# A change to a kernel

A Trainium2 kernel in raw Bass. Each change is traced through the code before it is run; then its result is given, and at the end why.

## The inputs

From the reference program:

~~~python
D_MODEL = 2048
BATCH = 1
SEQ = 512
DEPTH = 2
DEC_BATCH = 8
DEC_SEQ = 1
PAST_LEN = 2048
PAGE_SIZE = 128
HEAD_DIM = 128
H_A = D_MODEL // (2 * HEAD_DIM)
G_A = 2
R_A = H_A // G_A
CMP_BLOCK = 32
CMP_HID = 256
SEL_BLOCK = 64
N_SEL = 16
WINDOW = 512
H_B = D_MODEL // (2 * HEAD_DIM)
G_B = 2
R_B = H_B // G_B
H_IDX = 16
D_IDX = 128
TOPK_MAX = 256
D_CONV = D_MODEL
CONV_W = 3
N_BUCKETS = 32
REL_MAX_DIST = 1024
Q_BLOCK = 128
RMS_EPS = 1e-6
NEG = -1e30
SEL_FORCE = 1e4
N_ATT = (DEPTH + 1) // 2
N_CONV = DEPTH // 2
ATT_SPLIT = (H_A * HEAD_DIM,) + (G_A * HEAD_DIM,) * 6 + (3 * H_A, H_A * HEAD_DIM, H_B * HEAD_DIM, G_B * HEAD_DIM, G_B * HEAD_DIM, H_IDX * D_IDX, H_IDX, D_IDX, H_B * HEAD_DIM)
P_ATT = sum(ATT_SPLIT)
D_ATT_OUT = (H_A + H_B) * HEAD_DIM
kernel_name = 'hybrid_nsa_dsa_shortconv_decoder_step'
~~~

The reference program's inputs, by name, type and shape:

~~~text
x_prompt: float32 [1, 512, 2048]
x_sample: float32 [8, 1, 2048]
cache_nsa_cmp_k: float32 [1, 160, 128, 2, 128]
cache_nsa_cmp_v: float32 [1, 160, 128, 2, 128]
cache_nsa_slc_k: float32 [1, 160, 128, 2, 128]
cache_nsa_slc_v: float32 [1, 160, 128, 2, 128]
state_nsa_win_k: float32 [1, 8, 512, 2, 128]
state_nsa_win_v: float32 [1, 8, 512, 2, 128]
cache_dsa_k: float32 [1, 160, 128, 2, 128]
cache_dsa_v: float32 [1, 160, 128, 2, 128]
cache_dsa_idx_k: float32 [1, 160, 128, 128]
state_conv: float32 [1, 8, 2, 2048]
page_table: int32 [8, 16]
c_prompt: float32 [1, 2048]
c_sample: float32 [8, 2048]
w_ada: float32 [2, 2048, 6144]
b_ada: float32 [2, 6144]
norm_g: float32 [2, 2048]
rel_bias: float32 [32, 16]
w_in_att: float32 [1, 2048, 8360]
w_out_att: float32 [1, 2048, 2048]
cmp_pe_k: float32 [1, 32, 128]
cmp_w1_k: float32 [1, 4096, 256]
cmp_w2_k: float32 [1, 256, 128]
cmp_pe_v: float32 [1, 32, 128]
cmp_w1_v: float32 [1, 4096, 256]
cmp_w2_v: float32 [1, 256, 128]
w_in_conv: float32 [1, 2048, 8192]
conv_w: float32 [1, 3, 2048]
conv_b: float32 [1, 2048]
w_out_conv: float32 [1, 2048, 2048]
final_norm_g: float32 [2048]
~~~

## The kernel

This version passes the check below. Parts that the changes do not touch are left out, as marked.

~~~python
from contextlib import ExitStack, contextmanager
import concourse.bass as bass
from concourse import mybir
F32 = mybir.dt.float32
F32R = mybir.dt.float32r
I32 = mybir.dt.int32
ALU = mybir.AluOpType
ACT = mybir.ActivationFunctionType
AX = mybir.AxisListType.X
P = 128
D = 2048
KT = D // P
T = 512
TT = T // P
NS = 8
# ... lines 16 to 18 left out
G = 2
NH = 8
NI = 16
PAST = 2048
PG = 16
# ... lines 24 to 35 left out
QA, KC, VC, KS, VS, KW, VW, ZA, QB, KB, VB, QI, KI, ZB, GW = 0, 8, 10, 12, 14, 16, 18, 20, 28, 36, 38, 40, 56, 57, 65
# ... lines 37 to 51 left out
class Kernel:
# ... lines 53 to 55 left out
        self.psum = ctx.enter_context(nc.psum_tensor("psum", [P, 8, 512], F32))
    def sb(self, name, shape, dt=F32, ctx=None):
        return (ctx or self.ctx).enter_context(self.nc.sbuf_tensor(name, shape, dt))
    def sem(self, name):
        handle = self.nc.alloc_semaphore(name=f"{name}_{self.stages}")
        if self.stages:
            self.stage_sems.append(handle)
# ... lines 63 to 81 left out
        return self.nc.dram_tensor(name, shape, F32, kind="Internal").ap()
class Split:
    def __init__(self, k, entry=None, turns=1):
# ... lines 85 to 87 left out
        self.high, self.used = k.sem("sp_high"), k.sem("sp_used")
    def hi(self, act, s, j=0):
        k, n = self.k, self.entry(s)
        act.wait_ge(k.w_in[n % 4], j * (16 * self.turns) + 16 * (n // 4 + 1))
        act.wait_ge(self.used, j * 4 + (s + 1))
# ... lines 93 to 97 left out
    def matmuls(self, pe, s, j, banks, ready=None):
# ... lines 99 to 101 left out
        for kt in range(KT):
# ... lines 103 to 107 left out
        mm.then_inc(self.used, 1)
    def part(self, pe, s, banks, kts, ready):
# ... lines 110 to 113 left out
        for kt in kts:
# ... lines 115 to 118 left out
        if kts[-1] == KT - 1:
            mm.then_inc(self.used, 1)
    def pair(self, pe, s, banks, ready):
        k = self.k
        for step in range(KT + 4):
            for i, kt in ((0, step), (1, step - 4)):
# ... lines 125 to 136 left out
                if kt == KT - 1:
                    mm.then_inc(self.used, 1)
# ... lines 139 to 143 left out
class Ada:
    def __init__(self, k, ctx, bank, tag):
        self.k, self.bank = k, bank
        self.rows_kept, self.turned, self.kept = (k.sem(f"ada_{n}") for n in ("rows_kept", "turned", "kept"))
# ... lines 148 to 151 left out
    def slot(self, pe, n, q, c, j=0, turns=0):
        k = self.k
        if q == 0:
            pe.wait_ge(self.rows_kept, j + (c + 1))
        pe.wait_ge(k.w_in[n % 4], j * (16 * turns) + 16 * (n // 4 + 1))
        for a in range(4):
            mm = pe.matmul(k.psum[32 * a:32 * a + 32, self.bank, :], k.c32[:, q * 4 + a, :], k.w[:, n % 4, a * 512:(a + 1) * 512], start=(q == 0), stop=(q == 3))
        mm.then_inc(k.w_free[n % 4], 1)
    def keep_rows(self, act, n, c, j=0, turns=0):
        act.wait_ge(self.k.w_free[n % 4], j * turns + (n // 4 + 1))
        act.wait_ge(self.turned, j + (c + 1))
        act.activation(self.rows[:, :], self.k.psum[:, self.bank, :], ACT.Copy).then_inc(self.rows_kept, 1)
    def turn(self, pe, c, j=0):
        k = self.k
        pe.wait_ge(self.rows_kept, j + (c + 2))
        pe.wait_ge(self.kept, j + (c + 1))
# ... lines 168 to 170 left out
    def add_bias(self, dve, at, c, j=0):
        k = self.k
        dve.wait_ge(self.turned, j + (c + 2))
        dve.tensor_tensor(k.adaT[:, at, :], k.psum[:, self.bank + 1, 0:4 * C9].rearrange("p (f c) -> p f c", c=C9), k.vT[:, at].unsqueeze(2).broadcast_to([P, 4, C9]), ALU.add).then_inc(self.kept, 1)
class Norm:
    def __init__(self, k, layer, ctx, hp=None, buffers=None):
        self.k, self.layer, self.hp = k, layer, hp
        self.at, self.steps = 48 * layer, 0
# ... lines 179 to 203 left out
    def then(self, ins):
# ... lines 205 to 207 left out
    def stats(self, dve, count=KT + 2, bank=0):
        k, step, then = self.k, self.step, self.then
# ... lines 210 to 215 left out
        dve.wait_ge(step, then(dve.reciprocal(t[:, :], rs[:, :])))
        dve.wait_ge(step, then(dve.tensor_tensor(rs[:, :], t[:, :], t[:, :], ALU.mult)))
        dve.wait_ge(step, then(dve.tensor_tensor(rs[:, :], rs[:, :], v[:, :], ALU.mult)))
        dve.wait_ge(step, then(dve.tensor_scalar(rs[:, :], rs[:, :], -0.5, 1.5, ALU.mult, ALU.add)))
        dve.wait_ge(step, then(dve.tensor_tensor(rs[:, :], rs[:, :], t[:, :], ALU.mult)))
# ... lines 221 to 225 left out
    def sample_rows(self, dve, kts):
        k, step, then, n = self.k, self.step, self.then, kts.stop - kts.start
        hs = self.hs[:, kts, :]
        dve.wait_ge(step, then(dve.tensor_tensor(hs, k.xT[:, kts, T:TC], self.rs[:, T:TC].unsqueeze(1).broadcast_to([P, n, NS]), ALU.mult)))
        dve.wait_ge(step, then(dve.tensor_tensor(hs, hs, self.ab[:, kts, 1:C9], ALU.mult)))
        dve.tensor_tensor(hs, hs, k.adaT[:, self.at + kts.start:self.at + kts.stop, 1:C9], ALU.add).then_inc(self.scaled, 1)
    def group(self, dve, g):
        k, hp, hs = self.k, self.hp, self.hs
        kts = slice(4 * g, 4 * g + 4)
        dve.wait_ge(self.step, self.then(self.scales(dve, kts)))
# ... lines 236 to 255 left out
def stage_front(k):
    nc, ps = k.nc, k.psum
# ... lines 258 to 261 left out
    with ExitStack() as ctx:
# ... lines 263 to 271 left out
        with nc.Block() as block:
            @block.sync
            def _(sp):
                def slot(n):
                    m, q = divmod(n, 4)
                    load_weights(k, sp, front_entry(n), k.i["w_ada"][0, q * 512:(q + 1) * 512, m % 2 * D + m // 2 * 512:m % 2 * D + m // 2 * 512 + 512])
# ... lines 278 to 302 left out
            def _(pe):
                ada.start(pe)
                pe.sem_inc(norm.sum_mm, 2)
                pe.sem_inc(sp_.used, 2)
# ... lines 307 to 312 left out
                pe.transpose(ps[:, 7, 96:208], vecs[:, :], k.ident[0:112, 0:112]).then_inc(vec_turned, 1)
# ... lines 314 to 385 left out
            def _(dve):
# ... lines 387 to 400 left out
                for g in range(4):
                    for m in {1: (4,), 2: (5,), 3: (6, 7)}.get(g, ()):
                        add(m)
                    dve.wait_ge(ada.kept, 2 * g + 3)
# ... lines 405 to 408 left out
def stage_project(k):
    nc, ps = k.nc, k.psum
# ... lines 411 to 430 left out
    with ExitStack() as ctx:
# ... lines 432 to 436 left out
        with nc.Block() as block:
            @block.sync
            def _(sp):
                w = k.i["w_in_att"]
                def body(j, seg):
                    first, _, col, layer, acol = seg
# ... lines 443 to 458 left out
            def _(pe):
# ... lines 460 to 466 left out
                def body(j, seg):
                    first = seg[0]
                    for s in range(4):
# ... lines 470 to 472 left out
                        if s % 2:
                            for q in (s - 1, s):
                                ada.slot(pe, ada_entry(4 * first + q), q, first, j, 2)
# ... lines 476 to 485 left out
            def _(act):
                def step(t, j, first=False, last=False):
                    if not last and t >= 2:
                        sp_.hi(act, t + 1, j)
                    act.wait_ge(sp_.used, j * 4 + (t + 3))
# ... lines 491 to 527 left out
            def _(dve):
                def step(t, j, first=False, last=False):
                    if not last and t >= 2:
                        sp_.lo(dve, t + 1, j)
                    dve.wait_ge(sp_.used, j * 4 + (t + 3))
# ... lines 533 to 584 left out
def stage_rows_and_index(k):
    nc, ps = k.nc, k.psum
# ... lines 587 to 589 left out
    table_in, turned, kept = (k.sem(f"rw_{n}") for n in ("table_in", "turned", "kept"))
# ... lines 591 to 593 left out
    mm_done, relu_done, added, cut = (k.sem(f"ip_{n}") for n in ("mm", "relu", "added", "cut"))
# ... lines 595 to 598 left out
    with ExitStack() as ctx:
# ... lines 600 to 611 left out
        with nc.Block() as block:
            @block.sync
            def _(sp):
# ... lines 615 to 630 left out
                for n in range(SRC, NT):
                    sp.wait_ge(turned, n - SRC + 1)
                    load_tile(n)
                    for h in heads_after.get(n - 1, []):
# ... lines 635 to 643 left out
            def _(pe):
# ... lines 645 to 653 left out
                for n, (tile, name) in enumerate(tiles):
                    pe.wait_ge(tile_in[n % SRC], 16 * (n // SRC + 1))
                    if n:
                        pe.wait_ge(kept, 2 * n)
                    for g in range(parts(name)):
                        for i in range(TT):
                            at = i * 256 + g * P
                            pe.transpose(ps[:, at // 512, at % 512:at % 512 + P], src[:, n % SRC, g, i * P:(i + 1) * P], k.ident)
                        mm = pe.transpose(ps[0:NS, 2, g * P:(g + 1) * P], src[:, n % SRC, g, T:TC], k.ident)
# ... lines 663 to 665 left out
                    for h in heads_after.get(n, []):
# ... lines 667 to 670 left out
            def _(act):
# ... lines 672 to 676 left out
                act.wait_ge(kept, 2)
                nc.scalar.activation(k.gw[:, :, 0:NGA], k.gw[:, :, 0:NGA], ACT.Exp, scale=-1.0).then_inc(k.s_sig, 1)
                nc.scalar.activation(k.gws[:, 0:NGA], k.gws[:, 0:NGA], ACT.Exp, scale=-1.0).then_inc(k.s_sig, 1)
                for n, (tile, name) in enumerate(tiles):
                    if name:
                        width = P * parts(name)
                        act.wait_ge(kept, 2 * (n + 1))
# ... lines 684 to 687 left out
                        if name[:3] == "win":
                            out_s = out_s[:, :, WIN - 1:WIN]
                        act.dma_start(out_s.rearrange(flat_s), rows_s[:, n % 2, 0:width]).then_inc(rows_out[n % 2], 16)
                    for h in heads_after.get(n, []):
# ... lines 692 to 703 left out
            def _(dve):
                def add(h):
                    dve.wait_ge(relu_done, PIECES * (h + 1))
                    dve.wait_ge(added, h + 2)
                    for i in range(TT):
                        ins = dve.scalar_tensor_tensor(out=sc[:, off(i):off(i + 1)], in0=rl[:, h % 2, off(i):off(i + 1)], scalar=k.gw[:, i, NGA + h:NGA + h + 1],
                                                       in1=sc[:, off(i):off(i + 1)], op0=ALU.mult, op1=ALU.add)
                    ins.then_inc(added, 1)
                def queries():
                    dve.wait_ge(got, 16)
                    dve.wait_ge(zero, 2)
                    for pad, tile in ((k.qpa, QA), (k.qpb, QB)):
                        for s in range(NS):
                            at = s * 64 + s % 4 * NH
                            own = pad[:, at:at + 72].rearrange("p (g h) -> p g h", g=G)[:, :, 0:4]
                            dve.tensor_scalar(own, k.sT[:, tile:tile + NH, s].rearrange("p (g h) -> p g h", g=G), SCALE, None, ALU.mult).then_inc(step, 1)
# ... lines 720 to 722 left out
                for n, (tile, name) in enumerate(tiles):
# ... lines 724 to 726 left out
                    if not name:
                        dve.tensor_copy(k.gw[:, :, 0:NGA], whole[:, :, 0:NGA])
                        dve.tensor_copy(k.gw[:, :, NGA:NGW], whole[:, :, WI_ROW:WI_ROW + NI]).then_inc(kept, 1)
                        dve.tensor_copy(k.gws[:, 0:NGA], ps[0:NS, 2, 0:NGA])
                        dve.tensor_copy(k.gws[:, NGA:NGW], ps[0:NS, 2, WI_ROW:WI_ROW + NI]).then_inc(kept, 1)
# ... lines 732 to 734 left out
                    dve.tensor_copy(rows[:, n % 2, :, 0:width], whole[:, :, 0:width]).then_inc(kept, 1)
                    dve.tensor_copy(rows_s[:, n % 2, 0:width], ps[0:NS, 2, 0:width]).then_inc(kept, 1)
# ... lines 737 to 746 left out
                    for h in heads_after.get(n - 1, []):
# ... lines 748 to 777 left out
def stage_index_sample(k):
    nc, ps = k.nc, k.psum
    arrived = [k.sem("is_arrived0"), k.sem("is_arrived1")]
    turned, kept, used, qcopy, relu_done, summed, scored, step = (k.sem(f"is_{n}") for n in
        ("turned", "kept", "used", "qcopy", "relu", "summed", "scored", "step"))
    with ExitStack() as ctx:
        pg = k.sb("is_pages", [P, 2, PG, P], ctx=ctx)
        kt = k.sb("is_keys", [P, 2, PAST], ctx=ctx)
# ... lines 786 to 788 left out
        with nc.Block() as block:
# ... lines 790 to 797 left out
            def _(pe):
                pe.sem_inc(turned, 8)
                pe.sem_inc(used, 2)
                pe.sem_inc(kept, 2)
# ... lines 802 to 806 left out
                def turn_keys(j2, s):
                    pe.wait_ge(arrived[s % 2], (j2 + s - s % 2) * (8 * PG) + 16 * PG)
                    for c in range(4):
                        pe.wait_ge(kept, j2 * 4 + (4 * s + c + 1))
                        for g in range(4):
                            mm = pe.transpose(ps[:, 5 + c % 2, g * P:(g + 1) * P], pg[:, s % 2, c * 4 + g, :], k.ident)
                        mm.then_inc(turned, 1)
                def add_logits(j2, s):
                    pe.wait_ge(qcopy, j2 + (s + 1))
                    pe.wait_ge(kept, j2 * 4 + (4 * s + 6))
                    for c in range(4):
                        mm = pe.matmul(ps[:, c, :], qs[:, s % 2, :], kt[:, s % 2, c * 512:(c + 1) * 512], start=False, stop=True, skip_group_check=True)
                    mm.then_inc(used, 1)
                turn_keys(0, 0)
                with pe.Fori(0, NS // 2 - 1) as j:
                    for s in range(2):
                        turn_keys(j * 2, s + 1)
                        add_logits(j * 2, s)
                turn_keys(0, NS - 1)
                add_logits(0, NS - 2)
                add_logits(0, NS - 1)
# ... lines 828 to 832 left out
            def _(act):
# ... lines 834 to 837 left out
                act.wait_ge(used, NS + 2)
# ... lines 839 to 843 left out
            def _(dve):
                with dve.Fori(0, NS // 2) as j:
                    for b in range(2):
                        dve.wait_ge(used, j * 2 + (b + 1))
                        dve.tensor_copy(qs[:, b, :], k.qpi[:, bass.ds(j * 256 + b * P, P)]).then_inc(qcopy, 1)
                        for c in range(4):
                            dve.wait_ge(turned, j * 8 + (8 + 4 * b + c + 1))
                            dve.tensor_copy(kt[:, b, c * 512:(c + 1) * 512], ps[:, 5 + c % 2, :]).then_inc(kept, 1)
# ... lines 852 to 861 left out
def stage_compress(k):
    nc, ps = k.nc, k.psum
    names = ("w", "prompt", "pe_turned", "pe_kept", "parts", "parts_kept", "pe_mm", "bias", "turned", "kept", "picked_p", "picked_s", "hid", "x", "exp",
             "act", "step", "hid_turned", "hid_kept", "out", "done", "arrived0", "arrived1")
    sems = [k.sem("cz_" + n) for n in names]
    w_got, prompt_in, pe_turned, pe_kept, parts, parts_kept, pe_mm, bias, turned, kept, picked_p, picked_s, hid, x_done, exp_done, act_done, step, hid_turned, hid_kept, out_mm, done, arr0, arr1 = sems
    arrived = [arr0, arr1]
    KINDS = "kv"
    LAST = 2 * NS + 1
    def kind_of(n):
        return KINDS[n] if n < 2 else KINDS[(n - 2) // NS]
    with ExitStack() as ctx:
# ... lines 874 to 879 left out
        xt = k.sb("cz_xt", [P, 2, CB, G * NCB], ctx=ctx)
        xp = xt[:, 1, :, :].rearrange("p l c -> p (l c)").rearrange("p (i c) -> p i c", i=G)[:, :, 0:G * T]
# ... lines 882 to 885 left out
        with nc.Block() as block:
            @block.sync
            def _(sp):
                for i, which in enumerate(KINDS):
                    sp.dma_start(pe_n[:, i, :], k.i["cmp_pe_" + which][0]).then_inc(w_got, 16)
                    sp.dma_start(w2[:, i, :, :], k.i["cmp_w2_" + which][0].rearrange("(c d) n -> d c n", d=P)).then_inc(w_got, 16)
                for i, t in enumerate((KC, VC)):
                    sp.dma_start(xp[:, i, :].rearrange("p (g c) -> p g c", g=G), k.proj[t:t + 2, :, 0:T].rearrange("g p c -> p g c")).then_inc(prompt_in, 16)
                for i, which in enumerate(KINDS):
# ... lines 895 to 899 left out
            def _(pe):
                pe.sem_inc(turned, 8)
                pe.sem_inc(kept, 2)
                pe.wait_ge(w_got, 64)
                for i in range(2):
                    mm = pe.transpose(ps[:, 6, i * CB:(i + 1) * CB], pe_n[:, i, :], k.ident[0:CB, 0:CB])
# ... lines 906 to 908 left out
                for i, which in enumerate(KINDS):
# ... lines 910 to 920 left out
                def turn_hidden(j2, n):
                    pe.wait_ge(act_done, j2 + (n + 1))
                    for c in range(2):
                        mm = pe.transpose(ps[:, 6, c * P:(c + 1) * P], hc[:, c * P:(c + 1) * P], k.ident)
                    mm.then_inc(hid_turned, 1)
                def second(j2, n):
                    i = KINDS.index(kind_of(n))
# ... lines 928 to 934 left out
                def turn_rows(j2, m, c8):
# ... lines 936 to 938 left out
                    pe.wait_ge(kept, j2 * 8 + (8 * m + c8 + 1))
                    for g in range(G):
                        for q in range(2):
                            mm = pe.transpose(ps[:, 4 + c % 2, g * 256 + q * P:g * 256 + (q + 1) * P], pg[:, hf, 2 * c + q, g * P:(g + 1) * P], k.ident)
                    mm.then_inc(turned, 1)
                TURN = {3: 2, 8: 3, 13: 4, 17: 5, 22: 6, 26: 7}
                def unit(j2, m, last=False):
# ... lines 946 to 948 left out
                    pe.wait_ge(kept, j2 * 8 + (8 * m + 2))
# ... lines 950 to 982 left out
            def _(act):
                def copy(o, i):
                    return nc.scalar.activation(o, i, ACT.Copy)
                def keep_rows(j2, m, banks):
                    for c in banks:
                        act.wait_ge(turned, j2 * 8 + (8 * m + c + 9))
                        to = xt[:, m % 2, :, :].rearrange("p l (g n) -> p g n l", g=G)[:, :, c * 8:(c + 1) * 8, :]
                        copy(to, ps[:, 4 + c % 2, :].rearrange("p (g n l) -> p g n l", g=G, l=CB)).then_inc(kept, 1)
# ... lines 991 to 1026 left out
            def _(dve):
                def silu(j2, n):
                    i, base = KINDS.index(kind_of(n)), j2 * 2 + (2 * n + 1)
# ... lines 1030 to 1044 left out
                def pick(j2, n, scores, rounds, picked):
                    W = len(scores)
                    for q in range(rounds):
                        at = j2 * (2 * W * rounds) + 2 * W * (rounds * n + q)
# ... lines 1049 to 1052 left out
                        for i, (sc, b) in enumerate(scores):
                            dve.wait_ge(picked, at + (W + i + 1))
# ... lines 1055 to 1087 left out
def stage_attend_samples(k):
    nc, ps = k.nc, k.psum
    KINDS, VALUES = ("win", "slc", "dsa"), ("slc", "win", "dsa")
    PHASES = [(kind, 0) for kind in KINDS] + [(kind, 1) for kind in VALUES]
    INFO = {"slc": (0, PG, "cache_nsa_slc_k", "cache_nsa_slc_v", KS, "slc_v_s", 1),
            "win": (0, WIN // P, "state_nsa_win_k", "state_nsa_win_v", KW, "win_v_s", 2),
            "dsa": (1, PG, "cache_dsa_k", "cache_dsa_v", KB, "dsa_v_s", None)}
    vnew_in, turned, kept, used, padded, vused, o_kept, o_turned, added = (
        k.sem("at_" + n) for n in ("vnew", "turned", "kept", "used", "padded", "vused", "o_kept", "o_turned", "added"))
    top, maxed, top_all, shifted, topped, exped, summed, sum_all, rated, prob, diag, pt_mm, placed = (
        {kind: k.sem(f"at_{n}_{kind}") for kind in KINDS}
        for n in ("top", "maxed", "top_all", "shifted", "topped", "exp", "summed", "sum_all", "rated", "prob", "diag", "pt", "placed"))
    cs_mm, cs_step, cs_exp, cs_grouped, cs_out, cs_kept = (k.sem(f"cs_{n}") for n in ("mm", "step", "exp", "grouped", "out", "ct_kept"))
    arrived = k.arrived
    fills = [(kind, kv, f) for kind, kv in PHASES for f in range(NS * INFO[kind][1] // 8)]
    fill_of = {what: n for n, what in enumerate(fills)}
    shows, seen = [], [0] * SLOTS
    for n, (kind, _, _) in enumerate(fills):
        seen[n % SLOTS] += 16 * (2 if kind == "win" else 8)
        shows.append(seen[n % SLOTS])
    chunk0, run0, total, runs_all = {}, {}, 0, 0
    for kind in KINDS:
        chunk0[kind] = total
        total += NS * INFO[kind][1] // 2
# ... lines 1112 to 1117 stand in the diff
        more = k.sb("at_slots", [P, SLOTS - 4, 2048], ctx=ctx)
        kt = k.sb("at_kt", [P, 2, G, PAST], ctx=ctx)
        p = k.sb("at_p", [P, 2, 512], ctx=ctx)
        pts_all = k.sb("at_pts", [P, NS, PG, 32], ctx=ctx)
        pts_win = k.sb("at_ptw", [P, NS, WIN // P, 32], ctx=ctx)
        pns = k.sb("at_pns", [NS, 2, NS, 32], ctx=ctx)
        vnew = k.sb("at_vn", [NS, len(KINDS), 256], ctx=ctx)
        o = k.sb("at_o", [P, 2, 256], ctx=ctx)
        st = k.sb("at_st", [P, len(KINDS), 4, 2], ctx=ctx)
        tops = k.sb("at_tops", [2, 4, 32], ctx=ctx)
        pn = k.sb("at_pn", [32, len(KINDS), 2], ctx=ctx)
        pd = k.sb("at_pd", [32, len(KINDS), 2, NS], ctx=ctx)
        cs_p, cs_pt = p[0:NS * NH, 0, 0:2 * NCB].rearrange("r (a n) -> r a n", a=2), p[:, 1, 0:NS * NH]
        cs_st = k.sb("cs_stat", [NS * NH, 4], ctx=ctx)
        best = k.sb("cs_best", [NS * G, 8], ctx=ctx)
        def width(kind):
            return INFO[kind][1] * P // 4
        def logits(kind):
            if kind == "win":
                return ps[:, 7, 256:512].rearrange("p (a n) -> p a n", a=2)
            return ps[:, 0:2, :] if kind == "slc" else ps[:, 5:7, :]
        def pages_of(kind):
            return pts_win if kind == "win" else pts_all
        def slot(n):
            b = n % SLOTS
            return (k.w[:, b, :] if b < 4 else more[:, b - 4, :]).rearrange("p (a d) -> p a d", d=256)
        def fill(eng, n):
            if n >= SLOTS:
# ... lines 1146 to 1148 left out
                else:
                    eng.wait_ge(vused, run0[kind] + (2 * f + 2 if kind == "win" else f + 1))
            kind, kv, f = fills[n]
            name = INFO[kind][2 + kv]
            if kind == "win":
                for i in range(2):
                    eng.dma_start(slot(n)[:, 4 * i:4 * i + 4, :], k.i[name][0, 2 * f + i].rearrange("(n p) g d -> p n (g d)", p=P)).then_inc(arrived[n % SLOTS], 16)
            else:
                load_pages(k, eng, k.i[name], slot(n), arrived[n % SLOTS], f // 2, f % 2 * 8, 8)
        with nc.Block() as block:
            @block.sync
            def _(sp):
                for n in range(NEAR_FILLS, SLOTS, 2):
                    fill(sp, n)
                for i, kind in enumerate(KINDS):
                    src = k.o[INFO[kind][5]]
                    sp.dma_start(vnew[:, i, :], (src[0, :, WIN - 1] if kind == "win" else src[0, :, 0]).rearrange("s g d -> s (g d)")).then_inc(vnew_in, 16)
# ... lines 1166 to 1174 left out
            def _(pe):
                def start_new(kind):
                    mixer, ktile = INFO[kind][0], INFO[kind][4]
                    qp, to = (k.qpa, k.qpb)[mixer], ps[0:32, MISC[kind], :]
                    pe.matmul(to[:, 0:2], k.tabs[:, mixer, 0:32], k.hot[:, O_S + PAST:O_S + PAST + 1].broadcast_to([32, 2]), start=True, stop=True)
                    if kind == "dsa":
                        for sh in range(2):
                            pe.matmul(to[:, sh:sh + 1], k.const[0:NS, C_E8 + 32 * sh:C_E8 + 32 * sh + 32], k.mask_s[:, PAST:PAST + 1], start=False, stop=True, skip_group_check=True)
                    for s in range(NS):
                        for g in range(G):
                            pe.matmul(to[:, s // 4:s // 4 + 1], qp[:, (s * G + g) * 32:(s * G + g + 1) * 32], k.sT[:, ktile + g, s:s + 1], start=False, stop=True, skip_group_check=True)
                def start_logits(kind):
                    mixer, W = INFO[kind][0], width(kind)
                    hot0 = O_S + PAST - 4 * W
                    tab = k.tabs[:, mixer, 0:32]
                    to = logits(kind)
                    if kind == "win":
                        for c in range(4):
                            pe.matmul(to[32 * c:32 * c + 32], tab, k.hot[:, hot0 + c * W:hot0 + (c + 1) * W].unsqueeze(1).broadcast_to([32, 2, W]), start=True, stop=True)
                    else:
                        for sh in range(2):
                            for c in range(4):
                                pe.matmul(to[32 * c:32 * c + 32, sh, :], tab, k.hot[:, hot0 + c * W:hot0 + (c + 1) * W], start=True, stop=True)
                    if kind == "dsa":
                        for sh in range(2):
                            for c in range(4):
                                pe.matmul(to[32 * c:32 * c + 32, sh, :], k.const[0:NS, C_E8 + 32 * sh:C_E8 + 32 * sh + 32], k.mask_s[:, c * W:(c + 1) * W], start=False, stop=True, skip_group_check=True)
                def add_selection():
                    to = logits("slc")
                    for sh in range(2):
                        for c in range(4):
                            pe.matmul(to[32 * c:32 * c + 32, sh, :], k.const[0:NS * G, C_RT + 32 * sh:C_RT + 32 * sh + 32], k.msel[:, c * 8:(c + 1) * 8].unsqueeze(2).broadcast_to([NS * G, 8, 64]), start=False, stop=True, skip_group_check=True)
                    for sh in range(2):
                        pe.matmul(ps[0:32, MISC["slc"], sh:sh + 1], k.const[0:NS * G, C_RT + 32 * sh:C_RT + 32 * sh + 32], k.msel[:, 32:33], start=False, stop=True, skip_group_check=True)
                def compressed_logits():
                    pe.wait_ge(cs_step, 1)
                    pe.matmul(ps[0:NS * NH, 5, 0:NCB], k.tabs[:, 0, :], k.hot[:, O_C:O_C + NCB], start=True, stop=True)
                    for n in range(NS * G):
                        at = n // (4 * G) * 32
                        mm = pe.matmul(ps[at:at + 32, 5, 0:NCB], k.qpa[:, n * 32:(n + 1) * 32], k.kcmp[:, n // G + 1, (n % G) * NCB:(n % G + 1) * NCB], start=False, stop=True, skip_group_check=True)
                    mm.then_inc(cs_mm, 1)
                def compressed_groups():
                    pe.wait_ge(cs_step, 5)
                    pe.matmul(ps[0:NS * G, 6, 0:NCB], k.const[0:NS * NH, C_R16:C_R16 + NS * G], cs_p[:, 0, :], start=True, stop=True).then_inc(cs_grouped, 1)
                def compressed_outputs():
                    pe.wait_ge(cs_step, 8)
                    pe.transpose(ps[:, 5, 0:NS * NH], cs_p[:, :, :].rearrange("r a n -> r (a n)"), k.ident[0:NS * NH, 0:NS * NH]).then_inc(cs_out, 1)
                    pe.wait_ge(cs_kept, 1)
                    for n in range(NS * G):
                        s, g = n // G, n % G
# ... lines 1225 to 1251 stand in the diff
                def spread_tops(kind):
                    pe.wait_ge(top_all[kind], 1)
                    pe.matmul(ps[:, MISC[kind], 140:142], tops[:, :, :].rearrange("a c r -> a (c r)"), k.const[0:2, C_ID:C_ID + 2], start=True, stop=True).then_inc(shifted[kind], 1)
                def add_sums(kind):
                    pe.wait_ge(summed[kind], 1)
                    pe.matmul(ps[:, MISC[kind], 144:146], k.const[:, C_SUM:C_SUM + P], st[:, KINDS.index(kind), 2, :], start=True, stop=True).then_inc(sum_all[kind], 1)
                def turn_probabilities(kind):
                    pe.wait_ge(prob[kind], 2)
                    to = logits(kind)
                    for sh in range(2):
                        for b in range(width(kind) // P):
                            mm = pe.transpose(to[:, sh, b * P:(b + 1) * P], p[:, sh, b * P:(b + 1) * P], k.ident)
                    mm.then_inc(pt_mm[kind], 1)
                    pe.wait_ge(diag[kind], 2)
                    for sh in range(2):
                        mm = pe.transpose(ps[0:NS, MISC[kind], 148 + 32 * sh:180 + 32 * sh], pd[:, KINDS.index(kind), sh, :], k.ident[0:32, 0:32])
                    mm.then_inc(pt_mm[kind], 1)
                def add_values(kind, s):
                    i, npg = KINDS.index(kind), INFO[kind][1]
# ... lines 1271 to 1274 left out
                    pe.matmul(to[96:128], pns[:, int(kind == "win"), s, :], vnew[:, i, :], start=True, stop=False)
                    for a in range(npg):
# ... lines 1277 to 1280 left out
                        mm = pe.matmul(to[at:at + 32], pages_of(kind)[:, s, a, :], slot(n)[:, (s * npg + a) % 8, :], start=(a < 3), stop=(a >= npg - 4))
                        if a % 8 == 7 or a == npg - 1:
                            mm.then_inc(vused, 1)
                def turn_out(kind, s):
                    pe.wait_ge(o_kept, VALUES.index(kind) * NS + s + 1)
                    for g in range(G):
                        mm = pe.matmul(ps[:, OUT[kind], (g * NS + s) * NH:(g * NS + s + 1) * NH], o[:, s % 2, g * P:(g + 1) * P], k.const[:, C_S4:C_S4 + NH], start=True, stop=True)
                    mm.then_inc(o_turned, 1)
                def beside_keys(kind, s):
                    if s == 1:
                        turn_tops(kind)
                    if s == 2:
                        spread_tops(kind)
                    if s == 5:
                        add_sums(kind)
                    if s == 6:
                        turn_probabilities(kind)
                def values(kind, beside):
                    pe.wait_ge(placed[kind], 3 if kind == "win" else 9)
                    for s in range(NS):
                        add_values(kind, s)
                        if s:
                            turn_out(kind, s - 1)
                        if beside and s == 0:
                            turn_tops(beside)
                        if beside and s == 1:
                            spread_tops(beside)
                        if beside and s == 4:
                            add_sums(beside)
                        if beside and s == 5:
                            turn_probabilities(beside)
                    turn_out(kind, NS - 1)
                compressed_logits()
                start_new("win")
# ... lines 1315 to 1322 stand in the diff
                        start_new("slc")
# ... lines 1324 to 1347 stand in the diff
                values("win", None)
                values("dsa", None)
            @block.scalar
            def _(act):
                def exponentials(kind):
                    i, W = KINDS.index(kind), width(kind)
                    if i:
                        act.wait_ge(pt_mm[KINDS[i - 1]], 1)
                    act.wait_ge(topped[kind], 1)
                    for sh in range(2):
                        nc.scalar.activation(p[:, sh, 0:W], logits(kind)[:, sh, :], ACT.Exp, bias=st[:, i, 1, sh:sh + 1], accum_out=st[:, i, 2, sh:sh + 1]).then_inc(exped[kind], 1)
                    for sh in range(2):
                        nc.scalar.activation(pn[:, i, sh:sh + 1], ps[0:32, MISC[kind], sh:sh + 1], ACT.Exp, bias=st[0:32, i, 1, sh:sh + 1]).then_inc(exped[kind], 1)
                after = {fill_of["slc", 0, 5] + 6: "win", fill_of["dsa", 0, 5] + 6: "slc", fill_of["slc", 1, 3] + 6: "dsa"}
                for n in range(1, len(fills), 2):
                    if n >= NEAR_FILLS:
                        fill(act, n)
                    if n == 1:
                        act.wait_ge(cs_step, 3)
# ... lines 1367 to 1373 left out
            def _(dve):
# ... lines 1375 to 1389 left out
                def selection():
                    dve.wait_ge(cs_grouped, 1)
                    dve.wait_ge(cs_step, 6)
                    dve.tensor_reduce(k.msel[:, 0:NCB // 2], ps[0:NS * G, 6, 0:NCB].rearrange("p (n r) -> p n r", r=2), AX, ALU.add).then_inc(cs_step, 1)
# ... lines 1394 to 1404 left out
                        dve.max(best[:, :], k.msel[:, :]).then_inc(cs_step, 1)
                        dve.wait_ge(cs_step, n + 1)
                        settle(k, dve)
                        dve.match_replace(k.msel[:, :], best[:, :], k.msel[:, :], TAKEN).then_inc(cs_step, 1)
                        n += 2
                    dve.wait_ge(cs_step, n)
                    dve.tensor_scalar(k.msel[:, :], k.msel[:, :], TAKEN, NEG, ALU.not_equal, ALU.mult)
                def compressed_outputs():
                    R = NS * NH
                    dve.wait_ge(cs_out, 2)
                    for g in range(G):
                        def cols(t):
                            return t.rearrange("p (s h) -> p s h", h=NH)[:, :, g * 4:(g + 1) * 4]
                        dve.tensor_copy(cols(k.oS[:, 0, :]), cols(ps[:, 6 - g, 256:256 + R])).then_inc(cs_step, 1)
                def keep_keys(kind, s):
                    tb, u = INFO[kind][1] // 2, KINDS.index(kind) * NS + s
                    if u >= 2:
                        dve.wait_ge(used, u - 1)
# ... lines 1423 to 1429 stand in the diff
                    dve.reduce_max(st[:, i, 0, :], logits(kind), AX).then_inc(top[kind], 1)
                    dve.wait_ge(top[kind], 1)
                    dve.tensor_tensor(st[0:32, i, 0, :], st[0:32, i, 0, :], ps[0:32, MISC[kind], 0:2], ALU.max).then_inc(top[kind], 1)
                def all_tops(kind):
                    dve.wait_ge(maxed[kind], 1)
                    dve.tensor_reduce(tops[:, :, :], ps[0:2, MISC[kind], 8:8 + P].rearrange("p (c r) -> p r c", c=4).unsqueeze(1).broadcast_to([2, 4, 32, 4]), AX, ALU.max).then_inc(top_all[kind], 1)
                def shifts(kind):
                    dve.wait_ge(shifted[kind], 1)
                    dve.tensor_scalar(st[:, KINDS.index(kind), 1, :], ps[:, MISC[kind], 140:142], -1.0, None, ALU.mult).then_inc(topped[kind], 1)
                def sums(kind):
                    i = KINDS.index(kind)
                    dve.wait_ge(exped[kind], 4)
                    dve.tensor_tensor(st[0:32, i, 2, :], st[0:32, i, 2, :], pn[:, i, :], ALU.add).then_inc(summed[kind], 1)
                def probabilities(kind):
                    i, W, gate = KINDS.index(kind), width(kind), INFO[kind][6]
                    rate = st[:, i, 3, :]
                    dve.wait_ge(sum_all[kind], 1)
                    dve.reciprocal(rate, ps[:, MISC[kind], 144:146]).then_inc(rated[kind], 1)
# ... lines 1448 to 1451 left out
                    for sh in range(2):
                        dve.tensor_scalar(p[:, sh, 0:W], p[:, sh, 0:W], st[:, i, 3, sh:sh + 1], None, ALU.mult).then_inc(prob[kind], 1)
# ... lines 1454 to 1456 left out
                def place(kind):
                    i, npg = KINDS.index(kind), INFO[kind][1]
# ... lines 1459 to 1461 left out
                    if kind == "dsa":
                        dve.wait_ge(vused, run0["win"])
                    for sh in range(2):
                        for b in range(kb):
                            dve.tensor_copy(pages_of(kind)[:, 4 * sh:4 * sh + 4, b:npg:kb, 0:NH], logits(kind)[:, sh, b * P:(b + 1) * P].rearrange("p (c s h) -> p s c h", c=4, h=NH)).then_inc(placed[kind], 1)
                    dve.tensor_copy(pns[:, int(kind == "win"), :, 0:NH], ps[0:NS, MISC[kind], 148:212].rearrange("p (s h) -> p s h", h=NH)).then_inc(placed[kind], 1)
                def keep_out(kind, s):
                    v = VALUES.index(kind) * NS + s
                    dve.wait_ge(vused, run0[kind] + (s + 1) * (1 if kind == "win" else 2))
# ... lines 1471 to 1473 left out
                def add_out(kind):
                    i, mixer = KINDS.index(kind), INFO[kind][0]
                    dve.wait_ge(o_turned, (VALUES.index(kind) + 1) * NS)
                    for g in range(G):
                        def heads(t):
                            return t.rearrange("p (s h) -> p s h", h=NH)[:, :, g * 4:(g + 1) * 4]
                        own, to = heads(ps[:, OUT[kind], g * NS * NH:(g + 1) * NS * NH]), heads(k.oS[:, mixer, :])
                        if kind == "dsa":
                            dve.tensor_copy(to, own).then_inc(added, 1)
                        else:
                            dve.tensor_tensor(to, own, to, ALU.add).then_inc(added, 1)
# ... lines 1485 to 1497 left out
                def beside_keys(kind, s):
                    if s == 0:
                        own_tops(kind)
                    if s == 1:
                        all_tops(kind)
                    if s == 2:
                        shifts(kind)
                    if s == 4:
                        sums(kind)
                    if s == 5:
                        probabilities(kind)
                    if s == 6:
                        place(kind)
                compressed_tops()
                for s in range(NS):
                    keep_keys("win", s)
# ... lines 1514 to 1519 left out
                for s in range(NS):
                    keep_keys("slc", s)
                    beside_keys("win", s)
                for s in range(NS):
                    keep_keys("dsa", s)
                    beside_keys("slc", s)
                keep_outs("slc", "dsa")
                place("dsa")
                add_out("slc")
                keep_outs("win", None)
                add_out("win")
                keep_outs("dsa", None)
                add_out("dsa")
                dve.wait_ge(added, 6)
def prompt_programs(k, mixer, buffers, before=None):
    nc, ps = k.nc, k.psum
# ... lines 1536 to 1538 left out
    HG = NH // G
# ... lines 1540 to 1543 left out
    names = ("in0", "in1", "in2", "in3", "scaled", "qk", "added", "neg", "exp", "recip", "prob", "turned", "kept", "pv", "head", "fin",
             "cqk", "cstep", "csub", "cexp", "cprob", "cturned", "ckept", "cmask", "vc")
    sems = [k.sem("pa_" + n + "AB"[mixer]) for n in names]
    in0, in1, in2, in3, scaled, qk, added, neg, exped, recip, prob, turned, kept, pv, head, fin, cqk, cstep, csub, cexp, cprob, cturned, ckept, cmask_set, vc_out = sems
# ... lines 1548 to 1552 left out
    def sync(sp):
# ... lines 1554 to 1566 left out
        if A:
            for g in range(G):
                sp.dma_start(k.vcmp_rows[g], k.vcmp[g * NCB:g * NCB + 16, 0, :]).then_inc(vc_out, 16)
            with sp.Fori(0, G) as g:
# ... lines 1571 to 1582 left out
    def tensor(pe):
# ... lines 1584 to 1586 left out
        pe.sem_inc(kept, 2)
# ... lines 1588 to 1591 left out
        with pe.Fori(0, G) as g:
            for t in range(U + DV):
# ... lines 1594 to 1604 left out
                if DT <= t < U + DT:
                    v = t - DT
                    r, i, br = units[v]
                    if A and v % UH == 0:
                        pe.wait_ge(cprob, g * HG + (r + 1))
                        pe.wait_ge(ckept, g * HG + (r + 1))
                        for ii in range(TT):
                            mm = pe.transpose(ps[0:16, 7, ii * P:(ii + 1) * P], lc[:, ii, :], k.ident)
                        mm.then_inc(cturned, 1)
                    pe.wait_ge(prob, g * U + (v + 1))
                    pe.wait_ge(kept, g * U + (v + 1))
                    for c in range(i + 1):
                        mm = pe.transpose(ps[:, 2 + v % 2, c * P:(c + 1) * P], sc[:, v % ring, c * P:(c + 1) * P], k.ident)
                    mm.then_inc(turned, 1)
                if t >= DV:
# ... lines 1620 to 1627 left out
                    pe.wait_ge(kept, g * U + (v + 3))
                    for c in range(i + 1):
                        mm = pe.matmul(ps[:, o, i * P:(i + 1) * P], hv[:, r % SL, br, c, :], pt[:, v % ring, c * P:(c + 1) * P],
                                       start=(not A and v % UH == 0 and c == 0), stop=True, skip_group_check=True)
                    mm.then_inc(pv, 1)
    def scalar(act):
# ... lines 1634 to 1636 left out
        with act.Fori(0, G) as g:
            scale_q(g, 0)
            for t in range(U + DT):
# ... lines 1640 to 1650 left out
                if t >= DT:
# ... lines 1652 to 1659 left out
                    nc.scalar.activation(pt[:, v % ring, 0:P * (i + 1)], ps[:, 2 + v % 2, 0:P * (i + 1)], ACT.Copy).then_inc(kept, 1)
    def vector(dve):
        def logits(g, t):
            r, i, br = units[t]
            n = P * (i + 1)
            s = sc[:, t % ring, 0:n]
            dve.wait_ge(qk, g * U + (t + 1))
            if t >= ring:
                dve.wait_ge(turned, g * U + (t - ring + 1))
            bias = ht[:, r % SL, T - n:T]
            if A:
                settle(k, dve)
                dve.tensor_tensor_reduce(s, ps[:, t % 2, 0:n], bias, 1.0, TAKEN, ALU.add, ALU.max, st[:, t % ring, 0:1]).then_inc(added, 1)
                dve.wait_ge(added, g * U + (t + 3))
            else:
                dve.tensor_tensor(s, ps[:, t % 2, 0:n], bias, ALU.add).then_inc(added, 1)
                dve.wait_ge(added, g * U + (t + 3))
                settle(k, dve)
                dve.tensor_tensor_reduce(s, s, k.mask[:, off(i):off(i + 1)], 1.0, TAKEN, ALU.add, ALU.max, st[:, t % ring, 0:1]).then_inc(cstep, 1)
                dve.wait_ge(cstep, g * U + (t + 1))
            dve.tensor_scalar(st[:, t % ring, 1:2], st[:, t % ring, 0:1], -1.0, None, ALU.mult).then_inc(neg, 1)
# ... lines 1681 to 1731 left out
        with dve.Fori(0, G) as g:
            for t in range(U + DV + 1):
                if t < U:
                    r = units[t][0]
                    logits(g, t)
# ... lines 1737 to 1749 left out
    def gpsimd(pool):
# ... lines 1751 to 1757 left out
        with pool.Fori(0, G) as g:
# ... lines 1759 to 1806 left out
class Out:
# ... lines 1808 to 1813 left out
    def load_y(self, sp, kt, stored=None):
# ... lines 1815 to 1871 left out
    def updates(self, dve, between=None, following=None):
        k, sp_, t0, layer, t_ = self.k, self.sp_, self.t0, self.layer, self.t
        sums = self.norm.sq
        def update(s, j=0):
            f = j * 4 + s
            dve.wait_ge(sp_.used, j * 4 + (t0 + s + 3))
# ... lines 1878 to 1895 left out
        if between:
            between()
# ... lines 1898 to 1909 left out
def stage_out(k):
    nc = k.nc
    sp_ = Split(k)
    with ExitStack() as ctx:
        norm = Norm(k, 1, None, None, k.norm_buffers)
        out = Out(k, 0, ctx, sp_, 0, norm, k.y_ring)
        with nc.Block() as block:
# ... lines 1917 to 1924 left out
            def _(pe):
                pe.sem_inc(sp_.used, 2)
# ... lines 1927 to 1949 left out
def stage_conv(k):
    nc, ps = k.nc, k.psum
# ... lines 1952 to 1955 left out
    f_fin, f_turned, f_kept = (k.sem("fi_" + n) for n in ("fin", "turned", "kept"))
# ... lines 1957 to 1959 left out
    with ExitStack() as ctx:
# ... lines 1961 to 1973 left out
        with nc.Block() as block:
# ... lines 1975 to 2004 left out
            def _(pe):
                for s in range(4):
                    pe.sem_inc(freed[s], 1)
                pe.sem_inc(sp_.used, 2)
                pe.wait_ge(state_in, 16)
                for kt in range(KT):
                    mm = pe.transpose(ps[:, 4, kt * 16:(kt + 1) * 16], sn[:, kt * P:(kt + 1) * P], k.ident[0:16, 0:16])
# ... lines 2012 to 2024 left out
                for kt in range(KT):
                    mm = pe.transpose(ps[0:2 + NS, 4 + kt // 4, (kt % 4) * P:(kt % 4 + 1) * P], cu[:, kt, :], k.ident)
# ... lines 2027 to 2029 left out
                for g in range(4):
                    pe.wait_ge(f_fin, 4 * g + 4)
                    for i in range(TT + 1):
# ... lines 2033 to 2035 left out
                        for q in range(4):
                            mm = pe.transpose(ps[0:w, m % 8, q * P:(q + 1) * P], k.xT[:, 4 * g + q, i * P:i * P + w], k.ident)
# ... lines 2038 to 2043 left out
            def _(act):
                act.dma_start(sn, k.i["state_conv"][0].rearrange("s w d -> (s w) d")).then_inc(state_in, 16)
                act.dma_start(k.o["conv_s"][0, :, 0], k.i["state_conv"][0, :, 1]).then_inc(stored, 16)
                def channels(j, b, first=False, last=False):
# ... lines 2048 to 2051 left out
                    act.wait_ge(sp_.used, j * 4 + (t + 3))
                    nc.scalar.activation(two(hh[:, :]), halves(0), ACT.Copy).then_inc(freed[0], 1)
                    sp_.hi(act, t + 2, j)
                    act.wait_ge(sp_.used, j * 4 + (t + 4))
# ... lines 2056 to 2058 left out
                    act.wait_ge(sp_.used, j * 4 + (t + 6))
# ... lines 2060 to 2090 left out
            def _(dve):
                N = 8
                def channels(j, b, first=False, after=lambda: None):
# ... lines 2094 to 2104 left out
                    dve.wait_ge(sp_.used, j * 4 + (t + 5))
# ... lines 2106 to 2159 left out
        k.ident = k.const[:, C_ID:C_ID + P]
# ... lines 2161 to 2264 left out
def kernel(**inputs):
# ... lines 2266 to 2270 left out
    for name, a in list(inputs.items()) + list(shape_constants().items()):
        a = _np.ascontiguousarray(a)
        arrays[f"in_{name}"] = a
        ins[name] = nc.dram_tensor(f"in_{name}", a.shape, mybir.dt.from_np(a.dtype), kind="ExternalInput").ap()
# ... lines 2275 to 2279 left out
~~~

## The check

Each version is built for the chip and then run in the instruction-level simulator with its race detector on. The run must end, and the outputs must be finite and agree with the reference within bounds. A version can fail by a data race, a semaphore race, a deadlock, NaN or inf, wrong values, a read of memory that it has not written, or a refusal by the build. The simulator fills memory that was never written with NaN and refuses most reads of bytes that still belong to an earlier tile.

## Change 1, to the kernel above

~~~diff
--- before.py
+++ after.py
@@ -1112,6 +1112,14 @@
     for kind in VALUES:
         run0[kind] = runs_all
         runs_all += NS * (1 if kind == "win" else 2)
+    TURN_BANKS = {"win": ((3, 3), (4, 4)), "slc": ((3, 3), (4, 4), (6, 6)), "dsa": ((3, 3), (4, 4), (2, 7))}
+    turn_at, turn_after, taken = [], [], {}
+    for kind in KINDS:
+        for c in range(NS * INFO[kind][1] // 2):
+            banks = TURN_BANKS[kind][c % len(TURN_BANKS[kind])]
+            turn_at.append(banks)
+            turn_after.append(taken.get(banks))
+            taken[banks] = len(turn_at)
     MISC, OUT = {"slc": 2, "dsa": 7, "win": 7}, {"slc": 0, "dsa": 5, "win": 1}
     CS_STEPS = 14
     with ExitStack() as ctx:
@@ -1225,27 +1233,32 @@
                         at = s * NH + g * 4
                         mm = pe.matmul(ps[:, 6 - g, 256 + at:256 + at + 4], k.vcmp[g * NCB:(g + 1) * NCB, s + 1, :], cs_pt[g * NCB:(g + 1) * NCB, at:at + 4], start=True, stop=True)
                     mm.then_inc(cs_out, 1)
-                def turn_keys(kind, s):
+                def turn_keys(kind, s, then=None):
                     npg = INFO[kind][1]
+                    between = {0: 0, 1: 1} if kind == "win" else {2: 0, 5: 1}
                     for c in range(npg // 2):
                         q = chunk0[kind] + s * (npg // 2) + c
                         n = fill_of[kind, 0, (s * npg + 2 * c) // 8]
                         at = (s * npg + 2 * c) % 8
                         if at == 0:
                             pe.wait_ge(arrived[n % SLOTS], shows[n])
-                        if q >= 2:
-                            pe.wait_ge(kept, q - 1)
+                        if turn_after[q]:
+                            pe.wait_ge(kept, turn_after[q])
                         for g in range(G):
                             for a in range(2):
-                                mm = pe.transpose(ps[:, 3 + q % 2, g * 256 + a * P:g * 256 + (a + 1) * P], slot(n)[:, at + a, g * P:(g + 1) * P], k.ident)
+                                bank = turn_at[q][g]
+                                col = a * P + (256 if g or bank == 2 else 0)
+                                mm = pe.transpose(ps[:, bank, col:col + P], slot(n)[:, at + a, g * P:(g + 1) * P], k.ident)
                         mm.then_inc(turned, 1)
-                def add_logits(kind, s):
+                        if then and c in between:
+                            add_logits(*then, between[c])
+                def add_logits(kind, s, g):
                     qp, W, npg = (k.qpa, k.qpb)[INFO[kind][0]], width(kind), INFO[kind][1]
                     pe.wait_ge(kept, chunk0[kind] + (s + 1) * (npg // 2))
-                    for g in range(G):
-                        for c in range(4):
-                            mm = pe.matmul(logits(kind)[32 * c:32 * c + 32, s // 4, :], qp[:, (s * G + g) * 32:(s * G + g + 1) * 32], kt[:, s % 2, g, c * W:(c + 1) * W], start=False, stop=True, skip_group_check=True)
-                    mm.then_inc(used, 1)
+                    for c in range(4):
+                        mm = pe.matmul(logits(kind)[32 * c:32 * c + 32, s // 4, :], qp[:, (s * G + g) * 32:(s * G + g + 1) * 32], kt[:, s % 2, g, c * W:(c + 1) * W], start=False, stop=True, skip_group_check=True)
+                    if g == G - 1:
+                        mm.then_inc(used, 1)
                 def turn_tops(kind):
                     pe.wait_ge(top[kind], 2)
                     pe.transpose(ps[0:2, MISC[kind], 8:8 + P], st[:, KINDS.index(kind), 0, :], k.ident).then_inc(maxed[kind], 1)
@@ -1315,8 +1328,7 @@
                 start_logits("win")
                 turn_keys("win", 0)
                 for s in range(1, NS):
-                    turn_keys("win", s)
-                    add_logits("win", s - 1)
+                    turn_keys("win", s, ("win", s - 1))
                     if s == 1:
                         compressed_groups()
                     if s == 2:
@@ -1324,24 +1336,22 @@
                         start_logits("slc")
                     if s == 4:
                         compressed_outputs()
-                turn_keys("slc", 0)
-                add_logits("win", NS - 1)
                 pe.wait_ge(cs_step, CS_STEPS + 2)
-                start_logits("dsa")
+                turn_keys("slc", 0, ("win", NS - 1))
                 add_selection()
                 for s in range(1, NS):
-                    turn_keys("slc", s)
-                    add_logits("slc", s - 1)
+                    turn_keys("slc", s, ("slc", s - 1))
                     beside_keys("win", s)
-                turn_keys("dsa", 0)
-                add_logits("slc", NS - 1)
                 pe.wait_ge(placed["win"], 3)
                 start_new("dsa")
+                pe.wait_ge(kept, taken[(6, 6)])
+                start_logits("dsa")
+                turn_keys("dsa", 0, ("slc", NS - 1))
                 for s in range(1, NS):
-                    turn_keys("dsa", s)
-                    add_logits("dsa", s - 1)
+                    turn_keys("dsa", s, ("dsa", s - 1))
                     beside_keys("slc", s)
-                add_logits("dsa", NS - 1)
+                for g in range(G):
+                    add_logits("dsa", NS - 1, g)
                 pe.wait_ge(vnew_in, 16 * len(KINDS))
                 pe.wait_ge(padded, 3)
                 values("slc", "dsa")
@@ -1423,7 +1433,9 @@
                     for c in range(tb):
                         q = chunk0[kind] + s * tb + c
                         dve.wait_ge(turned, q + 1)
-                        dve.tensor_copy(kt[:, s % 2, :, c * 256:(c + 1) * 256], ps[:, 3 + q % 2, :].rearrange("p (g q) -> p g q", g=G)).then_inc(kept, 1)
+                        b0, b1 = turn_at[q]
+                        own = ps[:, b0, :].rearrange("p (g q) -> p g q", g=G) if b0 == b1 else ps[:, b0:b1 + 1:b1 - b0, 256:512]
+                        dve.tensor_copy(kt[:, s % 2, :, c * 256:(c + 1) * 256], own).then_inc(kept, 1)
                 def own_tops(kind):
                     i = KINDS.index(kind)
                     dve.wait_ge(used, (i + 1) * NS)
~~~

### Trace

1. The hunks, in order.
 - Setup: builds `TURN_BANKS` and `taken`, and the lists `turn_at` and `turn_after`, indexed by chunk number q. The win chunks use banks 3, 4; slc uses 3, 4, 6; dsa uses 3, 4 and the pair (2,7).
 - `turn_keys`: takes `then`, waits `kept` to `turn_after[q]`, chooses bank and column from `turn_at`, and calls `add_logits` between chunks.
 - `add_logits`: does one g per call; `used` rises only at g = 1.
 - Main tensor sequence: the `cs_step` wait comes before `turn_keys("slc", 0, …)`; `start_logits("dsa")` moves behind the slc keys with a new `kept` wait; the last dsa logits become a loop over g.
 - `keep_keys`: reads one bank, or banks 2 and 7 with a step, into `kt`.

2. The tables. `NS * INFO[kind][1] // 2` gives 16, 64, 64 chunks, so `chunk0` is 0, 16, 80. `taken[banks] = len(turn_at)` follows the append, hence holds q+1. Win c=0 and c=1 get None; win c=2 gets 1, meaning `kept >= 1`, the copy of q=0. Slc c=0 gets 15 (win c=14, bank 3), c=1 gets 16, c=2 (bank 6) None. Dsa c=0 gets 80 (slc c=63), c=1 gets 78 (slc c=61), c=2 None, c=5 gets 83. DVE adds one to `kept` per q, in q order. Reuse of a transpose buffer by another transpose is ordered.

3. Are addresses equal on both sides? For (3,3), `col = a*P + 256` when g=1 gives 0, 128, 256, 384; the reader's `(g q)` split agrees. For (2,7), g=0 goes to bank 2, columns 256 and 384, and g=1 to bank 7, columns 256 and 384. The reader `ps[:, 2:8:5, 256:512]` is banks 2 and 7, shape [128, 2, 256], equal to the destination. All fp32 on VectorE, one PSUM input. It closes.

4. Does the interleaving starve anything? Win s=1: turn q=2, `add_logits(win,0,0)` waits `kept >= 2`, turn q=3, then g=1 and `used`=1. DVE at win s=2 waits `used >= 1`. Slc s=0: after chunk 5 `used`=8; slc s=1 on DVE has u=9 and needs 8. Slc s=4 needs `used >= 11`, given during slc turn 3, chunk 5. Dsa s=0 needs 15, given during slc turn 7; `own_tops("slc")` needs 16, given during dsa turn 0. The last loop over g gives 24. The `kt` slots alternate by s%2, and `add_logits(s-1)` reads the slot that DVE is not filling. No cycle.

5. Can the earlier `cs_step >= 16` wait block? DVE's win loop needs at most `used >= 6`, already met by win logits 5, and `keep_keys("slc",0)` needs 7, met before the wait. The compressed work needs `cs_grouped` and `cs_out`, which the tensor queue raised at s=1 and s=4. Lines 1514 to 1519 that place those DVE calls are left out, but no printed dependence runs on slc turns. The same wait covers the first transposes into bank 6: DVE's two copies of compressed outputs from banks 6 and 5 raise `cs_step` before it.

6. `start_logits("dsa")` into banks 5 and 6 now waits `kept >= taken[(6,6)]`. The last bank-6 chunk is c=62, q=78, so the value is 79, and DVE has copied it. `placed["win"] >= 3` is reached at slc s=6 on DVE, which needs `used` 13; the tensor queue has passed that. It closes.

7. Do transposes spoil accumulation? A clearing write clears bits over a bank × quadrants, not data. In bank 7 the dsa new-key sums finish in `start_new("dsa")` before any dsa transpose; in bank 2 the slc sums finish in `add_selection()`. Later writes to those MISC columns are single `start=True` matmuls or transposes. The transposed win probabilities in bank 7, columns 256:512, were consumed by `place("win")` before `placed` reached 3. Values close.

8. Are banks 2 and 7 otherwise quiet while dsa keys turn? Bank 7 holds only dsa sums, not read until `own_tops("dsa")`. Bank 2 is `MISC["slc"]`, and exactly then `beside_keys("slc", s)` runs. DVE's `own_tops` reads `ps[0:32, 2, 0:2]`, `all_tops` reads `ps[0:2, 2, 8:136]`, `shifts` reads `ps[:, 2, 140:142]`, and ACT's `exponentials("slc")` reads `ps[0:32, 2, sh:sh + 1]`. The bytes differ from columns 256:512. The bank and quadrant do not.

9. Is any of that ordered? After `keep_keys("dsa",0)`, DVE (`kept` = 88) goes to `own_tops("slc")`. The tensor queue at dsa s=1 starts c=8, pair (2,7), with `turn_after` = 86, the copy of c=5. That wait is met while DVE is still on c=6, so the bank-2 transposes may fall before or during DVE's bank-2 read. No semaphore ties them: c=8 does not wait for `top["slc"]`, and `own_tops` waits only `used >= 16` and its own `top`.

10. A middle trip, ACT: `exponentials("slc")` starts on `topped["slc"]`, raised by DVE at dsa s=2. The two large activations read banks 0 and 1, then two read bank 2, quadrant 0. Meanwhile DVE continues `keep_keys("dsa",3)` without waiting for ACT; its c=26 and c=29 copies read banks 2 and 7 over all partitions, and the tensor queue transposes c=26, 29 into bank 2. The next tie to ACT is `sums` at s=4 (`exped >= 4`). ACT read against VectorE read and against TensorE write are both free to meet.

11. What is the rule? The Trainium skill's page on PSUM says two engines on one bank × 32-partition quadrant at once collide, disjoint columns and read-against-read included, and tells authors to guard by bank × quadrant, not by address. Before the change, banks 3 and 4 carried every key transpose, and bank 2 was touched only by the slc statistics chain, itself linked by `top`, `maxed`, `topped`, `exped`. The remaining question is whether the simulated schedule and the detector count such a pair; no printed line decides how it judges a bank pair.

12. Other operands: transposes stay within one bank each and `kt` is unchanged; no new SBUF is allocated. The fill waits at lines 1146 to 1148 are left out, but the `turned` and `kept` numbering that they could use is unchanged.

13. Weighing: table arithmetic, slot reuse, progress and values all close. The open fault is bank 2 shared between key transposes or copies for dsa and the slc statistics, on three engines with no order. It is met first at dsa s=0/1 (DVE read against c=8) and again at s=3 with ACT. The forecast is a PSUM bank conflict, with a pass possible if only overlapping bytes are judged.

Verdict before the run: it fails with a data race (chance of passing: 40 in 100).

### Result

The version failed with a data race.

~~~text
PsumBankConflict: PSUM bank conflict (core 0): DVE READ(psum) and the earlier PE WRITE(psum) both use PSUM bank 2, partitions 0-31, and nothing orders them: the earlier instruction is PE instruction #9122 and engine DVE is only synchronized with PE instructions through #9120.
Prior Instruction I-11700 :  PE Matmult out=[dt.float32@psum_set+1408:[[4096, 128], [1, 128]]] in=[dt.float32@const_set:[[570, 128], [1, 128]], dt.float32@at_slots_set+4352:[[8192, 128], [1, 128]]] start_tensor_calc=True stop_tensor_calc=True is_transpose=True tile_size=(128, 128) tile_position=(0, 0) 
Current Instruction I-14695 : DVE TensorTensor wait:S[at_top_slc_6]>=1 out=[dt.float32@at_st_set+8:[[24, 32], [1, 2]]] in=[dt.float32@at_st_set+8:[[24, 32], [1, 2]], dt.float32@psum_set+1024:[[4096, 32], [1, 2]]] op=AluOpType.max  update:S[at_top_slc_6]++1
~~~

## Trying a fix

Step 9 found it: `psum_set+1408` is bank 2, column 384, a dsa key transpose into pair (2,7); `psum_set+1024` is the `ALU.max` read in `own_tops("slc")`. Dsa keys must avoid bank 2, since step 10's ACT reads are equally unordered.

~~~diff
--- before.py
+++ after.py
@@ -1113,5 +1113,5 @@
         run0[kind] = runs_all
         runs_all += NS * (1 if kind == "win" else 2)
-    TURN_BANKS = {"win": ((3, 3), (4, 4)), "slc": ((3, 3), (4, 4), (6, 6)), "dsa": ((3, 3), (4, 4), (2, 7))}
+    TURN_BANKS = {"win": ((3, 3), (4, 4)), "slc": ((3, 3), (4, 4), (6, 6)), "dsa": ((3, 3), (4, 4))}
     turn_at, turn_after, taken = [], [], {}
     for kind in KINDS:
~~~

Dsa chunks now use banks 3 and 4 only, so the slc statistics keep bank 2. The tables recompute: dsa c=0 waits `kept` 80, c=1 waits 78, c=2 waits 81, all reachable. The third slc buffer and the interleaved logits stay. DVE's `keep_keys` needs only logits of two samples earlier, and `own_tops("slc")` needs those of slc sample 7, given during dsa turn 0, so no cycle appears. What remains is a hidden conflict around bank 6 or a left-out wait; the printed `cs_step` and `kept` waits cover the known ones. Chance of passing: 88 in 100.

The patched version passed the check.

The run confirms that the build and the simulator accept dsa keys in banks 3 and 4 only; the patched version was not run on a chip. This cures the fault, ACT's reads included. It gives up the third dsa buffer but keeps slc's and the interleaved logits. "Dsa keys must avoid bank 2" is too strong: `own_tops("slc")` follows the copies of dsa sample 0, and a semaphore could order later chunks.

## Why change 1 failed

The deciding rule goes by bank × 32-partition quadrant, not by bytes. It comes from the Trainium skill's page on PSUM. The `own_tops` line also stands in the starting kernel, where key transposes used only `3 + q % 2`, so no key transpose or copy entered the statistics' bank.

A chip would be harmed when the accesses overlap: the page gives `PSUM_COLLISION`, status 1004 and wrong read data.

The trace in hindsight. Step 9 decided it, and its counts hold: 80 + 6 copies for chunk 8's wait, and 80 + 8 when DVE enters `own_tops("slc")`.

Step 11 left open whether the detector counts disjoint columns. The result settles that it does. The cited page had already given the chip's rule, and the doubt about the detector kept the chance of passing too high.

The run stopped before the ACT overlap of step 10 could be tested. The patched version moves dsa transposes and copies out of bank 2, so it lacks both faults. Step 11's statement that bank 2 belonged to the slc chain leans partly on left-out `add_values` lines; the verdict does not need it.

To carry over. When writes such as key transposes are moved into a PSUM bank that other data already uses, list every engine's access to that bank and quadrant in that phase. Any two accesses by different engines must be ordered, for example by semaphore waits, directly or through a chain, even where the columns are disjoint.
